# A change to a kernel

A Trainium2 kernel in Tile for eight cores. Each change is traced through the code before it is run; then its result is given, and at the end why.

## The inputs

From the reference program:

~~~python
D_MODEL = 1024
BATCH = 1
SEQ = 1024
DEPTH = 1
H_A = 4
DK_A = 128
DV_A = 128
W_A = H_A * DV_A
CONV_W = 4
CHUNK = 64
H_B = 4
R_KV = 128
DV_B = 128
W_B = H_B * DV_B
H_IDX = 8
D_IDX = 64
TOPK_MAX = 256
Q_BLOCK = 128
N_BUCKETS = 32
MAX_EXACT = 16
MAX_DIST = 128
EPS = 1e-6
SPLITS = (3 * W_A, W_A, H_A, H_A, H_B * R_KV, R_KV, W_B, H_IDX * D_IDX, D_IDX, H_IDX)
SPLIT_OFFSETS = (3072 // 2, 2048, 2052, 2056, 2568, 2696, 3208, 3720, 3784)
D_IN = 3792
kernel_name = 'hybrid_gdn_dsa_parallel_heads'
_drawn_inputs = setup_float32
def setup_float32(seed: int = 0) -> dict:
    key = jax.random.key(0)
    ks = jax.random.split(key, 16)
    nrm = jax.random.normal
    x = nrm(ks[0], (BATCH, SEQ, D_MODEL), jnp.float32)
    c = nrm(ks[1], (BATCH, D_MODEL), jnp.float32)
    w_ada = nrm(ks[2], (DEPTH, D_MODEL, 3 * D_MODEL), jnp.float32) * (0.5 * D_MODEL ** -0.5)
    b_ada = 0.01 * nrm(ks[3], (DEPTH, 3 * D_MODEL), jnp.float32)
    g_pre = 1.0 + 0.05 * nrm(ks[4], (DEPTH, D_MODEL), jnp.float32)
    w_in = nrm(ks[5], (DEPTH, D_MODEL, D_IN), jnp.float32) * (D_MODEL ** -0.5)
    conv_w = nrm(ks[6], (DEPTH, CONV_W, 3 * W_A), jnp.float32) * (CONV_W ** -0.5)
    a_log = jnp.log(jax.random.uniform(ks[7], (DEPTH, H_A), jnp.float32, 1.0, 16.0))
    dt = jnp.exp(jax.random.uniform(ks[8], (DEPTH, H_A), jnp.float32, math.log(1e-3), math.log(1e-1)))
    dt_bias = dt + jnp.log(-jnp.expm1(-dt))
    g_gdn = 1.0 + 0.05 * nrm(ks[9], (DEPTH, DV_A), jnp.float32)
    g_kv = 1.0 + 0.05 * nrm(ks[10], (DEPTH, R_KV), jnp.float32)
    w_uv = nrm(ks[11], (DEPTH, H_B, R_KV, DV_B), jnp.float32) * (R_KV ** -0.5)
    rel_bias = 0.5 * nrm(ks[12], (N_BUCKETS, H_B), jnp.float32)
    w_out = nrm(ks[13], (DEPTH, W_A + W_B, D_MODEL), jnp.float32) * ((W_A + W_B) ** -0.5)
    g_post = 1.0 + 0.05 * nrm(ks[14], (DEPTH, D_MODEL), jnp.float32)
    return {'x': x, 'c': c, 'w_ada': w_ada, 'b_ada': b_ada, 'g_pre': g_pre, 'w_in': w_in,
            'conv_w': conv_w, 'a_log': a_log, 'dt_bias': dt_bias, 'g_gdn': g_gdn, 'g_kv': g_kv,
            'w_uv': w_uv, 'rel_bias': rel_bias, 'w_out': w_out, 'g_post': g_post}
def setup_float32(seed=0):
    import zlib
    import numpy as np
    out = dict(_drawn_inputs(seed))
    spreads = {}
    factors = {'b_ada': 4.551, 'g_gdn': 3.967, 'g_kv': 7.648, 'rel_bias': 4.409, 'g_post': 3.984}
    for name, (base, spread) in spreads.items():
        noise = np.random.default_rng([zlib.crc32(name.encode()), seed]).standard_normal(out[name].shape)
        drawn = base * np.exp(spread * noise) if base else spread * noise
        out[name] = __import__('jax').numpy.asarray(drawn.astype(out[name].dtype))
    for name, factor in factors.items():
        out[name] = (out[name] * factor).astype(out[name].dtype)
    return out
def setup_inputs():
    return {k: jnp.asarray(v).astype(jnp.bfloat16) for k, v in setup_float32(0).items()}
~~~

## The kernel

This version passes the check below. Parts that the changes do not touch are left out, as marked.

~~~python
import math
import numpy as np
import ml_dtypes
import concourse.bass as bass
import concourse.tile as tile
from concourse import mybir
from concourse.replica_groups import get_cc_xor_peer_info
from concourse.kernels.custom_comms.mesh import tile_mesh_allgather_device, tile_mesh_alltoall_device
F = mybir.dt.float32
B = mybir.dt.bfloat16
A = mybir.AluOpType
AF = mybir.ActivationFunctionType
X = mybir.AxisListType.X
GROUPS = [list(range(8))]
EPS = 1e-6
NB = 11
BIG = 1.0e30
def input_shard_spec():
    return {
        "w_ada": (None, None, ("core_a", "core_b", "hbm")),
        "b_ada": (None, ("core_a", "core_b", "hbm")),
    }
def _bucket_onehot():
    d = 1023 - np.arange(2048)
    n = np.maximum(d, 0)
    nf = np.maximum(n, 1).astype(np.float32)
    large = 16 + (np.log(nf / np.float32(16)) / np.float32(math.log(128 / 16)) * np.float32(16)).astype(np.int32)
    large = np.minimum(large, 31)
    b = np.where(n < 16, n, large)
    oh = np.zeros((32, 2048), np.float32)
    oh[b, np.arange(2048)] = (d >= 0)
    return oh
def _consts():
# ... lines 34 to 40 left out
    for b in (1, 2, 4, 8, 16, 32, 64):
        cols.append(((c // (2 * b) == r // (2 * b)) & (c // b % 2 == 1) & (r // b % 2 == 0)) * (-1.0 if b == 1 else 1.0))
    b = 1
    cols.append(((c // (2 * b) == r // (2 * b)) & (r // b % 2 == 1) & (c // b % 2 == 0)) * -1.0)
# ... lines 45 to 48 left out
def kernel(tc, ins, outs):
    nc = tc.nc
    V, S, G, PE, SP = nc.vector, nc.scalar, nc.gpsimd, nc.tensor, nc.sync
# ... lines 52 to 60 left out
    cap_d = nc.inline_tensor(np.stack([cap, flag], 1), name="rowcap")
    w = 0.49 * 2.0 ** -np.arange(1, NB + 1)
    i9 = np.concatenate([np.arange(9), np.stack([-w, w], 1).reshape(-1)])
    i9 = np.tile(i9.astype(np.float32)[None, :], (128, 1))
    i9_d = nc.inline_tensor(i9, name="iota9")
    pid = SP.partition_id()
    with (
# ... lines 68 to 70 left out
        tc.tile_pool(name="dr", bufs=1, space=bass.MemoryType.DRAM) as dr,
        tc.manual_schedule(engines={mybir.EngineType.SP, mybir.EngineType.PE, mybir.EngineType.Activation, mybir.EngineType.DVE, mybir.EngineType.Pool}),
    ):
        def st(shape, dt, name, tag=None):
            return sb.tile(shape, dt, name=name, tag=tag or name)
        def wt(shape, dt, name, bufs=2, tag=None):
            return wk.tile(shape, dt, name=name, tag=tag or name, bufs=bufs)
        def pa(name, shape=(128, 512), dt=F):
            return ps.tile(list(shape), dt, name=name, tag="pa", bufs=2)
        def pb(name, shape=(128, 1024), dt=F):
            return ps.tile(list(shape), dt, name=name, tag="pb", bufs=2)
        def pc(name, shape=(128, 512), dt=F):
            return ps.tile(list(shape), dt, name=name, tag="pc", bufs=2)
        def after(inst, *deps):
            for d in deps:
                tc.add_manual_dep(inst.ins, d.ins.name, mybir.DependencyInfo(mybir.DependencyClass.Sync, mybir.DependencyReason.DATA), reason="load order")
            return inst
        def behind(dep, inst):
            tc.add_manual_dep(inst.ins, dep.ins.name, mybir.DependencyInfo(mybir.DependencyClass.NoSync, mybir.DependencyReason.DATA), reason="issue order")
            return inst
        def mm(o, l, r, start=True, stop=True, **kw):
            return PE.matmul(o, l, r, start=start, stop=stop, **kw)
        def bc(ap, shape):
            return ap.broadcast_to(shape)
        warm = st([128, 1], F, "warm")
        V.memset(warm[:], 0.0)
        rows = st([64, 128], B, "rows")
        cb = st([128, 18, 128], B, "cb")
        cbv = cb_d[:].rearrange("p (m c) -> p m c", c=128)
        SP.dma_start(out=rows[0:8, :], in_=ins["c"].rearrange("o (k p) -> (o k) p", p=128))
        S.dma_start(out=cb[:, 0, :], in_=cbv[:, 0, :])
        wada = st([128, 8, 384], B, "wada", tag="u6")
        SP.dma_start(out=wada[:], in_=ins["w_ada"][0].rearrange("(k p) c -> p k c", p=128))
        S.activation(out=warm[:], in_=warm[:], func=AF.Silu)
        bada = st([1, 384], B, "bada")
        SP.dma_start(out=bada[:], in_=ins["b_ada"][:, :])
        xr = st([128, 1024], B, "xr")
        SP.dma_start(out=xr[:], in_=ins["x"][0][bass.ds(pid * 128, 128), :])
        xh = st([3, 1024], B, "xh")
        hoff = (pid * 128 + 1021) % 1024
        SP.dma_start(out=xh[:], in_=ins["x"][0][bass.ds(hoff, 3), :])
        SP.dma_start(out=rows[8:16, :], in_=ins["g_pre"].rearrange("o (k p) -> (o k) p", p=128))
        SP.dma_start(out=rows[16:64, :], in_=ins["conv_w"][0].rearrange("j (t p) -> (j t) p", p=128))
        capt = st([128, 2], F, "capt")
        SP.dma_start(out=capt[:], in_=cap_d[bass.ds(pid * 128, 128), :])
        gkv = st([128, 128], B, "gkv")
        SP.dma_start(out=gkv[:], in_=ins["g_kv"].broadcast_to([128, 128]))
        ohw = st([32, 1152], B, "ohw", tag="smask")
        SP.dma_start(out=ohw[:], in_=oh_d[:, bass.ds(896 - pid * 128, 1152)])
        relb = st([32, 4], B, "relb")
        SP.dma_start(out=relb[:], in_=ins["rel_bias"][:, :])
        ident = cb[:, 0, :]
        MS, MI, ML = cb[:, 4, :], cb[:, 5, :], cb[:, 6, :]
# ... lines 124 to 131 left out
        def rsqrt(o, ms, n):
            G.tensor_tensor(out=o, in0=ms, in1=nhalf[0:ms.shape[0], 0:n], op=A.pow)
        pt = ps.tile([128, 64], B, name="rowsT", tag="pa", bufs=2)
        PE.transpose(pt[:, 0:8], rows[0:8, :], ident[0:8, 0:8])
        cgw = st([128, 64], F, "cgw")
        V.tensor_copy(out=cgw[:, 0:8], in_=pt[:, 0:8])
        cs = st([128, 8], F, "cs")
        S.activation(out=cs[:], in_=cgw[:, 0:8], func=AF.Silu)
        chl = st([128, 8, 2], B, "chl")
        V.tensor_copy(out=chl[:, :, 0], in_=cs[:])
        V.tensor_tensor(out=chl[:, :, 1], in0=cs[:], in1=chl[:, :, 0], op=A.subtract)
        pm = pa("pm")
        for i in range(3):
            for k in range(8):
# ... lines 146 to 148 left out
        ss = st([128, 1], F, "ss")
        S.activation(out=junk[:], in_=xr[:], func=AF.Square, accum_out=ss[:])
        V.tensor_scalar(out=ss[:], in0=ss[:], scalar1=1.0 / 1024, scalar2=EPS, op0=A.mult, op1=A.add)
        rstd = st([128, 1], F, "rstd")
# ... lines 153 to 162 left out
        ssh = st([3, 1], F, "ssh")
        S.activation(out=junk[0:3, :], in_=xh[:], func=AF.Square, accum_out=ssh[:])
        fsb = st([4, 1152], B, "fsb", tag="KC")
        V.tensor_scalar(out=ssh[:], in0=ssh[:], scalar1=1.0 / 1024, scalar2=EPS, op0=A.mult, op1=A.add)
# ... lines 167 to 170 left out
        V.tensor_copy(out=rhi[:], in_=rstd[:])
        rlo = st([128, 1], F, "rlo")
        V.tensor_tensor(out=rlo[:], in0=rstd[:], in1=rhi[:], op=A.subtract)
# ... lines 174 to 176 left out
        V.tensor_scalar(out=dhi[:], in0=ident, scalar1=rstd[:], scalar2=None, op0=A.mult)
        i_dlo = V.tensor_scalar(out=dlo[:], in0=ident, scalar1=rlo[:], scalar2=None, op0=A.mult)
        V.tensor_scalar(out=dh3[:], in0=cb[0:3, 0, 0:4], scalar1=rsth[:], scalar2=None, op0=A.mult)
        ptc = ps.tile([128, 64], B, name="convT", tag="pa", bufs=2)
        PE.transpose(ptc[:], rows[:], ident[0:64, 0:64])
        V.tensor_copy(out=cgw[:, 8:64], in_=ptc[:, 8:64])
        diag = st([128, 48, 128], B, "diag", tag="dg12")
        def mkdiag(i):
            e = V if i < 32 else G
            i = 12 * (i % 4) + (i // 4 + 4) % 12
            return e.tensor_scalar(out=diag[:, i, :], in0=ident, scalar1=cgw[:, 16 + i:17 + i], scalar2=None, op0=A.mult)
        V.scalar_tensor_tensor(out=gsc[:], in0=mflat[:, 8:16], scalar=1.0, in1=cgw[:, 8:16], op0=A.add, op1=A.mult)
        after(SP.dma_start(out=wI[:, :, 512:584], in_=w_in[:, :, 3720:3792]), i_mod)
        SP.dma_start(out=wI[:, :, 584:592], in_=w_in[:, :, 2048:2056])
        tri = st([128, 128], F, "tri")
        SP.dma_start(out=tri[:], in_=tri_d[:, :])
        dtb = st([128, 4], B, "dtb")
        SP.dma_start(out=dtb[:], in_=ins["dt_bias"].broadcast_to([128, 4]))
        alog = st([128, 4], B, "alog")
        SP.dma_start(out=alog[:], in_=ins["a_log"].broadcast_to([128, 4]))
        SP.dma_start(out=wG[:, :, 512:1024], in_=w_in[:, :, 512:1024])
        SP.dma_start(out=wI[:, :, 0:512], in_=w_in[:, :, 3208:3720])
        SP.dma_start(out=cb[:, 1:18, :], in_=cbv[:, 1:18, :])
# ... lines 200 to 203 left out
        for k in range(8):
            if k % 4 < 2:
                pxs.append((pb if k < 4 else pa)("px", (128, 256)))
            o = pxs[2 * (k // 4) + k % 2][:, k % 4 // 2 * 128:k % 4 // 2 * 128 + 128]
            mm(o, xr[:, k * 128:k * 128 + 128], dhi[:], True, False)
# ... lines 209 to 212 left out
        def hrow(k):
            src = pxs[2 * (k // 4) + k % 2][:, k % 4 // 2 * 128:k % 4 // 2 * 128 + 128]
            if k % 2 == 0:
                V.tensor_scalar(out=h32[:, k, :], in0=src, scalar1=gsc[:, k:k + 1], scalar2=mflat[:, k:k + 1], op0=A.mult, op1=A.add)
            else:
                S.activation(out=h32[:, k, :], in_=src, func=AF.Identity, scale=gsc[:, k:k + 1], bias=mflat[:, k:k + 1])
        def hhl(k):
            S.copy(out=hhi[:, k - 1:k + 1, 4:132], in_=h32[:, k - 1:k + 1, :])
            V.tensor_tensor(out=hlo[:, k - 1:k + 1, :], in0=h32[:, k - 1:k + 1, :], in1=hhi[:, k - 1:k + 1, 4:132], op=A.subtract)
        for k in (0, 1, 2, 3):
# ... lines 223 to 231 left out
        G.tensor_copy(out=wik2[:, :, 0:64], in_=wI[:, :, 512:576])
        i_wik = G.tensor_copy(out=wik2[:, :, 64:128], in_=wI[:, :, 512:576])
        def qdiags():
            for t in range(4):
                G.tensor_tensor(out=diag[:].rearrange("p (j t) c -> p j t c", j=4)[:, :, t, :], in0=bc(ident[:, None, :], [128, 4, 128]), in1=bc(cgw[:, 16:64].rearrange("p (j t) -> p j t", j=4)[:, :, t:t + 1], [128, 4, 128]), op=A.mult)
        hh = st([128, 8, 4], F, "hh")
        V.tensor_tensor(out=hh[:], in0=pxh[:, 0:32].rearrange("p (k t) -> p k t", t=4), in1=bc(gsc[:, :, None], [128, 8, 4]), op=A.mult)
        V.tensor_tensor(out=hh[:], in0=hh[:], in1=bc(mflat[:, 0:8, None], [128, 8, 4]), op=A.add)
        V.memset(hhi[:, :, 0:1], 0.0)
        V.tensor_scalar(out=hhi[:, :, 1:4], in0=hh[:, :, 0:3], scalar1=capt[:, 1:2], scalar2=None, op0=A.mult)
        for i in range(16):
            mkdiag(i)
        S.activation(out=warm[:], in_=warm[:], func=AF.Exp)
        payi = st([128, 128], B, "payi")
        payc = st([128, 256], B, "payc")
# ... lines 247 to 257 left out
        for i in range(3):
            pf = (pa, pb, pb)[i]("pf")
            mm(pf[0:4, 0:384], relb[:], ohw[:, 384 * i:384 * i + 384], True, True)
            pfs.append(pf)
        hiT = st([128, 128], B, "hiT")
        S.copy(out=hiT[:], in_=pik[:, 0:128])
        ba = st([128, 8], F, "ba")
        V.tensor_copy(out=ba[:], in_=piw[:, 8:16])
        V.tensor_copy(out=payi[0:64, :], in_=hiT[0:64, :])
        i_payi = V.tensor_tensor(out=payi[64:128, :], in0=pik[64:128, 0:128], in1=hiT[64:128, :], op=A.subtract)
        after(SP.dma_start(out=wG[:, :, 1024:1536], in_=w_in[:, :, 1024:1536]), i_payi)
        SP.dma_start(out=wG[:, :, 0:512], in_=w_in[:, :, 0:512])
        KI = st([128, 8, 128], B, "KI")
        tile_mesh_allgather_device(tc, KI[:], payi[:], "R p f -> S p R f", replica_groups=GROUPS)
        SP.dma_start(out=wR[:, :, 1032:1160], in_=w_in[:, :, 2568:2696])
        SP.dma_start(out=wR[:, :, 520:1032], in_=w_in[:, :, 2056:2568])
        caus = st([128, 1024], B, "caus")
        SP.dma_start(out=caus[:], in_=ca_d[:, bass.ds(896 - pid * 128, 1024)])
        iota9 = st([128, 9 + 2 * NB], F, "iota9")
        SP.dma_start(out=iota9[:], in_=i9_d[:, :])
        za = st([128, 4], F, "za")
        V.tensor_tensor(out=za[:], in0=ba[:, 4:8], in1=dtb[:], op=A.add)
        zab = st([128, 4], F, "zab")
        V.tensor_reduce(out=zab[:], in_=za[:, :, None], axis=X, op=A.max, apply_absolute_value=True)
        iw = st([128, 8], F, "iw")
        V.tensor_scalar(out=iw[:], in0=piw[:, 0:8], scalar1=float(8 ** -0.5 * 64 ** -0.5), scalar2=None, op0=A.mult)
        for i in range(16, 24):
            mkdiag(i)
        ea = st([128, 4], F, "ea")
        for i in range(3):
            pf = pfs[i]
            S.copy(out=fsb[:, 384 * i:384 * i + 384], in_=pf[0:4, 0:384])
        S.activation(out=ea[:], in_=alog[:], func=AF.Exp)
        S.activation(out=zab[:], in_=zab[:], func=AF.Exp, scale=-1.0)
        btan = st([128, 4], F, "btan")
        S.activation(out=btan[:], in_=ba[:, 0:4], func=AF.Exp, scale=-1.0)
        S.activation(out=zab[:], in_=zab[:], func=AF.Ln, bias=1.0)
        S.activation(out=warm[:], in_=warm[:], func=AF.Silu)
        V.scalar_tensor_tensor(out=za[:], in0=za[:], scalar=0.0, in1=zab[:], op0=A.max, op1=A.add)
        gg = st([128, 4], F, "gg")
        V.scalar_tensor_tensor(out=gg[:], in0=za[:], scalar=-1.0, in1=ea[:], op0=A.mult, op1=A.mult)
        beta = st([128, 4], F, "beta")
        V.tensor_scalar(out=btan[:], in0=btan[:], scalar1=1.0, scalar2=None, op0=A.add)
# ... lines 301 to 304 left out
        def proj(sl):
            if sl % 4 == 0:
                pus[0] = pb("pu")
            tt = (sl + 4) % 12
            o = pus[0][:, 256 * (sl % 4):256 * (sl % 4) + 132]
            for k in range(8):
                mm(o, wG[:, k, 128 * tt:128 * tt + 128], hhi[:, k, :], k == 0, k == 7)
            if sl % 4 == 3:
                (S.copy if sl > 3 else V.tensor_copy)(out=uT[:, sl - 3:sl + 1, :], in_=pus[0][:].rearrange("p (t c) -> p t c", c=256)[:, :, 0:132])
        def conv(sl):
            if sl % 4 == 0:
                pus[1] = pb("pcv")
            for j in range(4):
                mm(pus[1][:, 128 * (sl % 4):128 * (sl % 4) + 128], uT[:, sl, 1 + j:129 + j], diag[:, 12 * j + (sl + 4) % 12, :], j == 0, j == 3)
            if sl % 4 == 3:
                S.activation(out=y[:, sl - 3:sl + 1, :].rearrange("p a b -> p (a b)"), in_=pus[1][:, 0:512], func=AF.Silu)
        iqh = st([128, 512], B, "iqh")
        iql = st([128, 512], B, "iql")
        Q1 = st([128, 2, 2, 256], B, "Q1")
        Q2 = st([128, 2, 2, 256], B, "Q2")
        def rsq2(o, ms):
            G.tensor_scalar(out=o, in0=ms, scalar1=EPS, scalar2=None, op0=A.add)
            rsqrt(o, o, ms.shape[1])
        def iqmm(u):
            piq = pc("piq")
            for t in range(2):
                for k in range(8):
                    w = wI[:, k, 256 * u + 128 * t:256 * u + 128 * t + 128]
                    mm(piq[:, 128 * t:128 * t + 128], w, hhi[:, k, 4:132], k == 0, False)
                    mm(piq[:, 128 * t:128 * t + 128], w, hlo[:, k, :], False, k == 7)
            return piq
        def iqsplit(u, piq):
            S.copy(out=iqh[:, 256 * u:256 * u + 256], in_=piq[:, 0:256])
            V.tensor_tensor(out=iql[:, 256 * u:256 * u + 256], in0=piq[:, 0:256], in1=iqh[:, 256 * u:256 * u + 256], op=A.subtract)
        def iqstack(u):
            sel = pb("sel")
            cs_ = slice(256 * u, 256 * u + 256)
            mm(sel[:, 0:256], cb[:, 16, :], iqh[:, cs_])
            mm(sel[:, 256:512], cb[:, 17, :], iqh[:, cs_])
            mm(sel[:, 512:768], cb[:, 16, :], iql[:, cs_])
            mm(sel[:, 768:1024], cb[:, 17, :], iql[:, cs_])
            S.copy(out=Q1[:, u, :, :].rearrange("p a b -> p (a b)"), in_=sel[:, 0:512])
            V.tensor_copy(out=Q2[:, u, :, :].rearrange("p a b -> p (a b)"), in_=sel[:, 512:1024])
        acct = st([128, 1024], F, "acct", tag="gp")
        ups = {}
        r2 = st([128, 2, 1024], F, "r2", tag="wI")
        def umm(i):
            t, c = i // 2, i % 2
            pp2 = ups[i] = pb("pe")
            tl = slice(128 * (t % 2), 128 * (t % 2) + 128)
            for o in range(2):
                po = pp2[:, 512 * o:512 * o + 512]
                mm(po, Q1[:, t // 2, o, tl], KI[:, 4 * c:4 * c + 4, :], True, False)
                mm(po, Q2[:, t // 2, o, tl], KI[:, 4 * c:4 * c + 4, :], False, True)
        def urelu(i):
            r = ups[i, "r"] = (wt([128, 1024], F, "relu", 2)[:] if i % 2 else r2[:, i // 2 % 2, :])
            S.activation(out=r, in_=ups[i][:], func=AF.Relu)
        def uadd(i, o):
            t, c = i // 2, i % 2
            r, a, h = ups[i, "r"], acct[:, 512 * c:512 * c + 512], 2 * t + o
            if h == 0:
                V.tensor_scalar(out=a, in0=r[:, 0:512], scalar1=iw[:, 0:1], scalar2=None, op0=A.mult)
            else:
                V.scalar_tensor_tensor(out=a, in0=r[:, 512 * o:512 * o + 512], scalar=iw[:, h:h + 1], in1=a, op0=A.mult, op1=A.add)
        def uadds(i):
            for o in range(2):
                uadd(i, o)
                uadd(i + 1, o)
        def uhalf(i):
            umm(i)
            urelu(i)
        for sl in range(4):
            proj(sl)
        for i in range(24, 32):
            mkdiag(i)
        ssq = st([128, 8], F, "ssq")
        rqk = st([128, 8], F, "rqk")
        fac = st([128, 5, 4], F, "fac")
        qkb = st([128, 3, 4, 128], B, "qkb")
        kv = st([128, 4, 256], B, "kv")
        kg = st([128, 4, 128], B, "kg")
        dg = st([128, 4, 128], B, "dg")
        T3 = st([128, 3, 4, 128], B, "T3")
        junk3 = st([128, 128], B, "junk3")
        def norms(y0, c0):
            for i in range(4):
                if i < 2 or y0 == 8:
                    S.activation(out=junk2[:], in_=y[:, y0 + i, :], func=AF.Square, accum_out=ssq[:, c0 + i:c0 + i + 1])
                else:
                    V.tensor_tensor_reduce(out=junk3[:], in0=y[:, y0 + i, :], in1=y[:, y0 + i, :], scale=1.0, scalar=0.0, op0=A.mult, op1=A.add, accum_out=ssq[:, c0 + i:c0 + i + 1])
            rsq2(rqk[:, c0:c0 + 4], ssq[:, c0:c0 + 4])
        def flip(i, e):
            ptt = pa("ptt", (128, 4, 128), B)
            for h in range(4):
                PE.transpose(ptt[:, h, :], qkb[:, i, h, :], ident)
            (S.copy if e == "S" else V.tensor_copy)(out=T3[:, i, :, :], in_=ptt[:])
        iqsplit(0, iqmm(0))
        for sl in range(4):
            conv(sl)
        norms(0, 4)
        pg = pa("pg")
        for h in range(4):
            mm(pg[:, 128 * h:128 * h + 128], bc(gg[:, h:h + 1], [128, 128]), tri[:], True, True)
        pgc = pa("pgc")
        mm(pgc[:, 0:4], tri[:], gg[:], True, True)
        iqstack(0)
        piq1 = iqmm(1)
        gc = st([128, 8], F, "gc")
        V.tensor_copy(out=gc[:, 0:4], in_=pgc[:, 0:4])
        V.tensor_copy(out=gc[:, 4:8], in_=pg[:].rearrange("p (h j) -> p h j", h=4)[:, :, 127])
        d1 = wt([128, 4, 128], F, "d1", 1, tag="tht")
        V.tensor_tensor(out=d1[:], in0=pg[:].rearrange("p (h j) -> p h j", h=4), in1=bc(gc[:, 0:4, None], [128, 4, 128]), op=A.subtract)
        ngc = st([128, 8], F, "ngc")
        V.tensor_tensor(out=ngc[:, 0:4], in0=gc[:, 4:8], in1=gc[:, 0:4], op=A.subtract)
        egl = st([128, 8], F, "egl")
        S.activation(out=egl[:], in_=gc[:], func=AF.Exp)
        S.copy(out=iqh[:, 256:512], in_=piq1[:, 0:256])
        S.activation(out=d1[:], in_=d1[:], func=AF.Abs)
        e1 = st([128, 4, 128], B, "e1")
        S.activation(out=e1[:], in_=d1[:], func=AF.Exp, scale=-1.0)
        ekg = st([128, 4], F, "ekg")
        S.activation(out=ekg[:], in_=ngc[:, 0:4], func=AF.Exp)
        V.tensor_tensor(out=fac[:, 1, :], in0=rqk[:, 4:8], in1=beta[:], op=A.mult)
        for h in range(4):
            V.tensor_scalar(out=qkb[:, 1, h, :], in0=y[:, h, :], scalar1=rqk[:, 4 + h:5 + h], scalar2=None, op0=A.mult)
        for h in range(4):
            V.tensor_scalar(out=qkb[:, 2, h, :], in0=y[:, h, :], scalar1=fac[:, 1, h:h + 1], scalar2=None, op0=A.mult)
        V.tensor_tensor(out=iql[:, 256:512], in0=piq1[:, 0:256], in1=iqh[:, 256:512], op=A.subtract)
        umm(0)
# ... lines 434 to 437 left out
        G.tensor_copy(out=ghl[:, 0, :], in_=mflat[:, 16:24])
        G.tensor_tensor(out=ghl[:, 1, :], in0=mflat[:, 16:24], in1=ghl[:, 0, :], op=A.subtract)
        gp = st([128, 1024], F, "gp", tag="h32")
        gdr = dr.tile([8, 128], F, name="gdr")
        grow = st([8, 128], F, "grow", tag="xh")
        def gates():
            pgt = pb("pgt")
            for j in range(2):
                mm(pgt[0:8, 0:128], ghl[:, j, :], ident, j == 0, j == 1)
            S.copy(out=grow[:], in_=pgt[0:8, 0:128])
            SP.dma_start(out=gdr[:], in_=grow[:])
            ga = gdr[:]
            SP.dma_start(out=gp[:], in_=bass.AP(ga.tensor, ga.offset, [[0, 128], [1, 1024]]))
        EU = st([128, 4, 256], B, "EU")
        EL = st([128, 4, 128], B, "EL")
        EY = st([128, 4, 128], B, "EY")
# ... lines 454 to 456 left out
        G.tensor_tensor(out=EU[:, :, 0:128], in0=e1[:], in1=bc(cb[:, 4, None, :], [128, 4, 128]), op=A.mult)
        pl = pa("pl")
        for h in range(4):
            mm(pl[:, 128 * h:128 * h + 128], T3[:, 2, h, :], T3[:, 1, h, :])
        pu1 = pa("pu1")
        for h in range(4):
            mm(pu1[:, 128 * h:128 * h + 128], T3[:, 1, h, :], T3[:, 2, h, :])
        urelu(0)
        S.activation(out=warm[:], in_=warm[:], func=AF.Silu)
        umm(1)
        Tms, Yms = [], []
        UA = st([128, 4, 256], B, "UA")
# ... lines 469 to 472 left out
        V.tensor_tensor(out=T4, in0=fourh(pl), in1=EL[:], op=A.mult)
        V.tensor_tensor(out=Um[:, 0, :, :], in0=fourh(pu1), in1=E0[:], op=A.mult)
        V.tensor_tensor(out=T4, in0=T4, in1=idb, op=A.add)
# ... lines 476 to 478 left out
        V.tensor_tensor(out=Y4, in0=fourh(pu1), in1=EY[:], op=A.mult)
        G.tensor_tensor(out=Y4, in0=Y4, in1=idb, op=A.add)
# ... lines 481 to 487 left out
        V.tensor_tensor(out=UA[:, :, 0:128], in0=pu1[:].rearrange("p (h c) -> p h c", h=4), in1=EU[:, :, 0:128], op=A.mult)
        V.tensor_tensor(out=fac[:, 2, :], in0=fac[:, 1, :], in1=egl[:, 0:4], op=A.mult)
        V.tensor_tensor(out=fac[:, 3, :], in0=rqk[:, 4:8], in1=ekg[:], op=A.mult)
        for lv in range(1, 6):
            (V if lv < 3 else G).tensor_tensor(out=Um[:, lv, :, :], in0=UA[:, :, 0:128], in1=bc(cb[:, 8 + lv, None, :], [128, 4, 128]), op=A.mult)
        dgl = st([128, 4, 128], B, "dgl")
        def gscale(o, i_, f):
            G.tensor_tensor(out=o, in0=i_, in1=bc(f[:, :, None], [128, 4, 128]), op=A.mult)
        def attnmask():
            G.tensor_tensor(out=EU[:, :, 128:256], in0=e1[:], in1=bc(MI[:, None, :], [128, 4, 128]), op=A.mult)
        KC = st([128, 8, 256], B, "KC")
        bias = st([128, 4, 1024], B, "bias")
        fdr = dr.tile([4, 1152], B, name="fdr")
# ... lines 501 to 504 left out
        def ckv1():
            pck = pb("pck")
            for k in range(8):
                mm(pck[:, 0:128], hhi[:, k, 4:132], wR[:, k, 1032:1160], k == 0, k == 7)
            S.activation(out=junk2[:], in_=pck[:, 0:128], func=AF.Square, scale=float(128 ** -0.5), accum_out=ckss[:])
            S.copy(out=ckraw[:], in_=pck[:, 0:128])
            rsq2(ckr[:], ckss[:])
        def ckv2():
            V.scalar_tensor_tensor(out=payc[:, 0:128], in0=ckraw[:], scalar=ckr[:], in1=gkv[:], op0=A.mult, op1=A.mult)
            pct = ps.tile([128, 128], B, name="pct", tag="pb", bufs=2)
            PE.transpose(pct[:], payc[:, 0:128], ident)
            S.copy(out=payc[:, 128:256], in_=pct[:])
            tile_mesh_allgather_device(tc, KC[:], payc[:], "R p f -> S p R f", replica_groups=GROUPS)
        def moreloads():
            SP.dma_start(out=fdr[:], in_=fsb[:])
            SP.dma_start(out=bias[:], in_=bass.AP(fap.tensor, fap.offset, [[1, 128], [1152, 4], [1, 1024]]))
            SP.dma_start(out=wR[:, :, 0:512], in_=w_in[:, :, 1536:2048])
            SP.dma_start(out=wR[:, :, 1160:1672], in_=w_in[:, :, 2696:3208])
            SP.dma_start(out=ggdn[:], in_=ins["g_gdn"].broadcast_to([128, 128]))
            SP.dma_start(out=gpost[:], in_=ins["g_post"].broadcast_to([128, 1024]))
            SP.dma_start(out=wuv[:], in_=ins["w_uv"][0].rearrange("h r d -> r h d"))
        ggdn = st([128, 128], B, "ggdn")
        gpost = st([128, 1024], B, "gpost")
        wuv = st([128, 4, 128], B, "wuv")
        qbT = st([128, 512], B, "qbT")
        pqs = {}
        def qb(t):
            if t == 0:
                pqs[0] = pb("pqb")
            for k in range(8):
                mm(pqs[0][:, 128 * t:128 * t + 128], wR[:, k, 520 + 128 * t:648 + 128 * t], hhi[:, k, 4:132], k == 0, k == 7)
            if t == 3:
                S.mul(out=qbT[:], in_=pqs[0][:, 0:512], mul=float(128 ** -0.5))
        zA = st([128, 4, 128], F, "za_")
        zB = st([128, 4, 128], F, "zb_")
        def zproj(j, part):
            c0 = (0, 1160)[j]
            if part == 0:
                pqs[1] = (pb, pa)[j]("pz", (128, 512))
            o = pqs[1][:]
            for k in range(2 * part, 2 * part + 2):
                mm(o, hhi[:, k, 4:132], wR[:, k, c0:c0 + 512], k == 0, k == 7)
        def qprep():
            ptt = pa("ptt", (128, 4, 128), B)
            for h in range(4):
                PE.transpose(ptt[:, h, :], y[:, 8 + h, :], ident)
            S.copy(out=T3[:, 0, :, :], in_=ptt[:])
        def attn():
            pua = pa("pua")
            for h in range(4):
                mm(pua[:, 128 * h:128 * h + 128], T3[:, 1, h, :], T3[:, 0, h, :])
            S.copy(out=qkb[:, 1, :, :], in_=pua[:].rearrange("p (h c) -> p h c", h=4))
            G.tensor_tensor(out=UA[:, :, 128:256], in0=qkb[:, 1, :, :], in1=EU[:, :, 128:256], op=A.mult)
        QT = st([128, 4, 128], B, "QT")
        def qread():
            pq = pc("pq")
            for h in range(4):
                o = pq[:, 128 * h:128 * h + 128]
                mm(o, y[:, 8 + h, :], dg[:, h, :], True, False)
                mm(o, wn[:, h, :], UA[:, h, 128:256], False, True)
            S.copy(out=QT[:].rearrange("p a b -> p (a b)"), in_=pq[:])
        def kvprep():
            gscale(kv[:, :, 128:256], y[:, 4:8, :], beta[:])
        def dgprep():
            gscale(kg[:], y[:, 0:4, :], fac[:, 3, :])
            gscale(kv[:, :, 0:128], y[:, 0:4, :], fac[:, 2, :])
        wout = st([128, 8, 1024], B, "wout", tag="wG")
        wov = ins["w_out"][0].rearrange("(k p) c -> p k c", p=128)
        R = st([128, 4], F, "R")
        rec = st([128, 1], F, "rec")
        sbf = st([128, 1024], B, "sbf", tag="sbf")
        sshf = st([128, 1024], F, "sshf", tag="sshf")
        cnt = st([128, 1], F, "cnt")
        smask = st([128, 1024], B, "smask", tag="smask")
        mids = [0.0]
        def rowmax():
            for c in range(2):
                V.tensor_reduce(out=R[:, c:c + 1], in_=acct[:, 512 * c:512 * c + 512], axis=X, op=A.max, apply_absolute_value=True)
            V.tensor_tensor(out=R[:, 2:3], in0=R[:, 0:1], in1=R[:, 1:2], op=A.max)
            V.tensor_scalar(out=R[:, 3:4], in0=R[:, 2:3], scalar1=1e-30, scalar2=1.0 / 0.49, op0=A.max, op1=A.mult)
            V.reciprocal(rec[:], R[:, 3:4])
            V.scalar_tensor_tensor(out=sbf[:], in0=acct[:], scalar=rec[:], in1=caus[:], op0=A.mult, op1=A.add)
        def shift():
            G.tensor_tensor(out=sshf[:], in0=acct[:], in1=bc(R[:, 2:3], [128, 1024]), op=A.add)
            G.tensor_tensor(out=sshf[:], in0=sshf[:], in1=caus[:], op=A.add)
        def bisect(i):
            mid = mids[0]
            V.tensor_scalar(out=junk[:], in0=sbf[:], scalar1=mid if i == 0 else mid[:], scalar2=-256.5, op0=A.is_ge, op1=A.add, accum_out=cnt[:])
            st_ = iota9[:, 9 + 2 * i:11 + 2 * i]
            if i < NB - 1:
                if i > 0:
                    ab = wt([128, 2], F, "ab")
                    V.tensor_tensor(out=ab[:], in0=bc(mid[:], [128, 2]), in1=st_, op=A.add)
                else:
                    ab = st_
                lo_, hi_ = ab[:, 0:1], ab[:, 1:2]
            else:
                ab = wt([128, 2], F, "ab")
                V.tensor_tensor(out=ab[:, 1:2], in0=mid[:], in1=iota9[:, 9 + 2 * i - 1:10 + 2 * i - 1], op=A.add)
                lo_, hi_ = mid[:], ab[:, 1:2]
            m2 = wt([128, 1], F, "mid")
            V.tensor_scalar(out=m2[:], in0=cnt[:], scalar1=lo_, scalar2=hi_, op0=A.max, op1=A.min)
            mids[0] = m2
        def topfinish():
            hi = mids[0]
            V.tensor_scalar(out=junk[:], in0=sbf[:], scalar1=hi[:], scalar2=0.0, op0=A.is_ge, op1=A.add, accum_out=cnt[:])
            top = st([128, 9], F, "top")
            cand = st([128, 1024], F, "cand", tag="gp")
            V.scalar_tensor_tensor(out=cand[:], in0=sbf[:], scalar=hi[:], in1=sshf[:], op0=A.is_lt, op1=A.mult)
            V.max(out=top[:, 1:9], in_=cand[:])
            V.tensor_scalar(out=top[:, 0:1], in0=top[:, 1:2], scalar1=float(1.0 + 2.0 ** -23), scalar2=None, op0=A.mult)
            m = st([128, 1], F, "m")
            V.tensor_scalar(out=m[:], in0=cnt[:], scalar1=-1.0, scalar2=256.0, op0=A.mult, op1=A.add)
            V.tensor_scalar(out=m[:], in0=m[:], scalar1=8.0, scalar2=0.0, op0=A.min, op1=A.max)
            thr = st([128, 1], F, "thr")
            sel9 = st([128, 9], F, "sel9")
            V.scalar_tensor_tensor(out=sel9[:], in0=iota9[:, 0:9], scalar=m[:], in1=top[:], op0=A.is_equal, op1=A.mult, accum_out=thr[:])
            V.tensor_scalar(out=thr[:], in0=thr[:], scalar1=capt[:, 0:1], scalar2=-1e29, op0=A.min, op1=A.max)
            V.tensor_scalar(out=smask[:], in0=sshf[:], scalar1=thr[:], scalar2=-BIG, op0=A.is_lt, op1=A.mult)
        L = lambda f, *a: (lambda: f(*a))
        fills = [
# ... lines 626 to 628 left out
            [L(proj, 6), L(proj, 7), L(gates)], [L(conv, 4), L(conv, 5), L(conv, 6), L(conv, 7), L(kvprep), L(shift), L(gscale, dg[:], idb, egl[:, 0:4])],
            [L(bisect, 0), L(qb, 0)], [L(ckv2), L(qb, 1)],
            [L(bisect, 1), L(qb, 2)], [],
        ]
        pend = [None, None]
        for lv in range(6):
            for g in range(2):
                pp = (pa, pc)[g]("pp", (128, 256))
                for h in range(2):
                    mm(pp[:, 128 * h:128 * h + 128], Um[:, lv, 2 * g + h, :], Tms[g][:, h, :])
# ... lines 639 to 643 left out
            for g in range(2):
                pk = (pa, pc)[g]
                Tm, Ym, Pm = Tms[g], Yms[g], pend[g]
                if lv < 5:
                    T2 = wt([128, 2, 128], B, "Tm", 4)
                    pt2 = pk("pt2", (128, 256))
                    for h in range(2):
                        o = pt2[:, 128 * h:128 * h + 128]
                        mm(o, ident, Tm[:, h, :], True, False)
                        mm(o, Ym[:, h, :], Pm[:, h, :], False, True)
                    S.copy(out=T2[:].rearrange("p a b -> p (a b)"), in_=pt2[:])
                    Tms[g] = T2
                Y2 = wt([128, 2, 128], B, "Ym", 4)
                py = pk("py", (128, 256))
                for h in range(2):
                    o = py[:, 128 * h:128 * h + 128]
                    mm(o, ident, Ym[:, h, :], True, False)
                    mm(o, Pm[:, h, :], Ym[:, h, :], False, True)
                S.copy(out=Y2[:].rearrange("p a b -> p (a b)"), in_=py[:])
                Yms[g] = Y2
            for f in fills[2 * lv + 1]:
# ... lines 665 to 667 left out
        for g in range(2):
            pw = pa("pw")
            for hh_ in range(2):
                mm(pw[:, 256 * hh_:256 * hh_ + 256], Yms[g][:, hh_, :], kv[:, 2 * g + hh_, :])
            pv = pw[:].rearrange("p (h c) -> p h c", h=2)
            S.mul(out=wn[:, 2 * g:2 * g + 2, :], in_=pv[:, :, 0:128], mul=-1.0)
            S.copy(out=uu[:, 2 * g:2 * g + 2, :], in_=pv[:, :, 128:256])
        qb(3)
        bisect(2)
        bisect(3)
        sA = st([128, 8, 192], B, "sA")
        pMt = pa("pMt")
        for h in range(4):
            o = pMt[:, 128 * h:128 * h + 128]
            mm(o, ident, dgl[:, h, :], True, False)
            mm(o, wn[:, h, :], kg[:, h, :], False, True)
        pB = pa("pB")
        for h in range(4):
            mm(pB[:, 128 * h:128 * h + 128], kg[:, h, :], uu[:, h, :])
        sA2 = sA[:].rearrange("p (h t) c -> p h t c", t=2)
        S.copy(out=sA2[:, :, :, 0:128], in_=bc(pMt[:].rearrange("p (h c) -> p h c", h=4)[:, :, None, :], [128, 4, 2, 128]))
        S.copy(out=sA[:, :, 128:192], in_=pB[:].rearrange("p (d c) -> p d c", d=8))
        rA = st([128, 8, 192], B, "rA")
        tile_mesh_alltoall_device(tc, rA[:], sA[:], replica_groups=GROUPS)
        G.tensor_tensor(out=gp[:], in0=gp[:], in1=gpost[:], op=A.mult)
        for sl in range(8, 12):
            proj(sl)
        for i in range(4):
            zproj(0, i)
        lgs = {}
        def logits(h, cs=(0, 1)):
            if 0 in cs:
                lgs[h] = pb("lg")
            lg = lgs[h]
            for c in cs:
                o = lg[:, 512 * c:512 * c + 512]
                mm(o, qbT[:, 128 * h:128 * h + 128], KC[:, 4 * c:4 * c + 4, 128:256], True, False)
                mm(o, cb[:, 15, :], bias[:, h, 512 * c:512 * c + 512], False, True)
        sS = st([128, 8, 64], B, "sS")
        V.memset(sS[:, 0, :], 0.0)
        bisect(4)
        i_sc = S.copy(out=sS[:, 1, :], in_=rA[:, 0, 128:192])
        S.activation(out=zA[:].rearrange("p a b -> p (a b)"), in_=pqs[1][:], func=AF.Silu)
        G.tensor_tensor(out=zA[:], in0=zA[:], in1=bc(ggdn[:, None, :], [128, 4, 128]), op=A.mult)
        after(SP.dma_start(out=wout[:, 0:4, :], in_=wov[:, 0:4, :]), i_sc)
        for n in range(1, 7):
            pS = pc("pS")
            mm(pS[:, 0:64], ident, rA[:, n, 128:192], True, False)
            mm(pS[:, 0:64], rA[:, n, 0:128], sS[:, n, :], False, True)
            S.copy(out=sS[:, n + 1, :], in_=pS[:, 0:64])
            if n < 5:
                conv(n + 7)
                zproj(1, n - 1)
        rS = st([128, 8, 64], B, "rS")
        tile_mesh_alltoall_device(tc, rS[:], sS[:], replica_groups=GROUPS)
        qprep()
        sq = st([128, 4, 128], B, "sq", tag="sq")
        G.tensor_tensor(out=sq[:], in0=T3[:, 0, :, :], in1=T3[:, 0, :, :], op=A.mult)
        S.activation(out=zB[:].rearrange("p a b -> p (a b)"), in_=pqs[1][:], func=AF.Silu)
        logits(0, [0])
        attn()
        logits(0, [1])
        logits(1)
        pn = pa("pn")
        for h in range(4):
            mm(pn[:, h:h + 1], sq[:, h, :], ones[:, 0:1])
        S.activation(out=warm[:], in_=warm[:], func=AF.Exp)
        S.copy(out=ssq[:, 0:4], in_=pn[:, 0:4])
        rsq2(rqk[:, 0:4], ssq[:, 0:4])
        G.tensor_scalar(out=fac[:, 0, :], in0=rqk[:, 0:4], scalar1=float(128 ** -0.5), scalar2=None, op0=A.mult)
        G.tensor_tensor(out=fac[:, 4, :], in0=fac[:, 0, :], in1=fac[:, 0, :], op=A.mult)
        for i in range(5, NB):
            bisect(i)
        topfinish()
        rmx = st([128, 4], F, "rmx")
        nrm = st([128, 4], F, "nrm")
        rsm = st([128, 4], F, "rsm")
        rin = st([128, 4], F, "rin")
        ob = st([128, 8, 128], B, "ob")
        oT = st([128, 512], B, "oT")
        oTT = st([128, 8, 128], B, "oTT")
        PTs = wt([128, 2, 8, 128], B, "PTs", 2, tag="relu")
        PX = [wt([128, 2, 1024], B, "PX0", 2, tag="relu"), st([128, 2, 1024], B, "PX1", tag="gp")]
        PT3 = st([128, 8, 128], B, "PT3", tag="sbf")
        jms = st([128, 4, 1024], F, "jms", tag="wR")
        def rowmx(h):
            jm = jms[:, h, :]
            V.tensor_tensor_reduce(out=jm, in0=lgs[h][:], in1=smask[:], scale=-1.0, scalar=2.0 * BIG, op0=A.add, op1=A.min, accum_out=nrm[:, h:h + 1])
        def softmax(h):
            jm = jms[:, h, :]
            S.activation(out=PX[h // 2][:, h % 2, :], in_=jm, func=AF.Exp, scale=-1.0, bias=nrm[:, h:h + 1], accum_out=rsm[:, h:h + 1])
        def flipP(h):
            P, PT = PX[h // 2][:, h % 2, :], (PT3[:] if h == 3 else PTs[:, h % 2, :, :])
            ptp = pc("ptp", (128, 8, 128), B)
            for n in range(8):
                PE.transpose(ptp[:, n, :], P[:, 128 * n:128 * n + 128], ident)
            (S.copy if h == 2 else V.tensor_copy)(out=PT, in_=ptp[:])
        def av(h):
            PT = PT3[:] if h == 3 else PTs[:, h % 2, :, :]
            po2 = (pb if h == 1 else pa)("po2", (128, 256))
            for n in range(8):
                mm(po2[:, 0:128], KC[:, n, 0:128], PT[:, n, :], n == 0, n == 7)
            (S.copy if h > 0 else V.tensor_copy)(out=oT[:, 128 * h:128 * h + 128], in_=po2[:, 0:128])
            V.reciprocal(rin[:, h:h + 1], rsm[:, h:h + 1])
            lgs[h] = po2
        def uv(h):
            po2 = lgs[h]
            mm(po2[:, 128:256], oT[:, 128 * h:128 * h + 128], wuv[:, h, :])
            V.scalar_tensor_tensor(out=ob[:, 4 + h, :], in0=po2[:, 128:256], scalar=rin[:, h:h + 1], in1=zB[:, h, :], op0=A.mult, op1=A.mult)
        def delta():
            po_ = pa("po_")[:]
            for h in range(4):
                o = po_[:, 128 * h:128 * h + 128]
                mm(o, UA[:, h, 128:256], uu[:, h, :], True, False)
                i_po = mm(o, QT[:, h, :], rS[:, 2 * h:2 * h + 2, :], False, True)
            after(SP.dma_start(out=wout[:, 4:8, :], in_=wov[:, 4:8, :]), i_po)
            lgs["o"] = po_
        def delta0():
            po_ = lgs["o"]
            so = wt([128, 4, 128], F, "d1", 1, tag="tht")
            S.activation(out=so[:].rearrange("p a b -> p (a b)"), in_=po_, func=AF.Square, scale=float(128 ** -0.5))
            lgs["s"] = so
        def delta1():
            V.tensor_reduce(out=oss[:], in_=lgs["s"][:], axis=X, op=A.add)
            G.tensor_tensor(out=oss[:], in0=oss[:], in1=fac[:, 4, :], op=A.mult)
            rsq2(ors[:], oss[:])
            G.tensor_tensor(out=ors[:], in0=ors[:], in1=fac[:, 0, :], op=A.mult)
        def delta2():
            po_ = lgs["o"]
            for h in range(4):
                V.scalar_tensor_tensor(out=ob[:, h, :], in0=po_[:, 128 * h:128 * h + 128], scalar=ors[:, h:h + 1], in1=zA[:, h, :], op0=A.mult, op1=A.mult)
        def flipO(k0, n):
            ptt = pc("ptt2", (128, n, 128), B)
            for k in range(n):
                PE.transpose(ptt[:, k, :], ob[:, k0 + k, :], ident)
            (S.copy if n > 1 else V.tensor_copy)(out=oTT[:, k0:k0 + n, :], in_=ptt[:])
        pmx = []
        def mix(c, ks):
            if len(pmx) <= c:
                pmx.append(pb("pmx%d" % c)[:, 0:512])
            for k in ks:
                mm(pmx[c], oTT[:, k, :], wout[:, k, 512 * c:512 * c + 512], k == 0, k == 7)
        oss = st([128, 4], F, "oss")
        ors = st([128, 4], F, "ors")
        rowmx(0)
        softmax(0)
        logits(2)
        qread()
        rowmx(1)
        logits(3)
        delta()
        softmax(1)
        delta0()
        rowmx(2)
        rowmx(3)
        delta1()
        softmax(2)
        flipP(0)
        flipP(1)
        softmax(3)
        av(0)
        flipP(2)
        uv(0)
        av(1)
        delta2()
        flipP(3)
        av(2)
        uv(1)
        flipO(0, 4)
        av(3)
        flipO(4, 1)
        uv(2)
        mix(0, range(4))
        flipO(5, 1)
        uv(3)
        mix(1, range(4))
        flipO(6, 1)
        flipO(7, 1)
        for c in range(2):
            mix(c, range(4, 8))
        spans = [(1, 2), (2, 4), (4, 8)]
        tags = [("u6", "gp"), ("uT", "Q1"), ("dg12", "wI")]
        land = [[st([128, b_ - a_, 512], B, "land%d%d" % (g, c), tag=tags[g][c]) for c in range(2)] for g, (a_, b_) in enumerate(spans)]
        for g in range(3):
            for c in range(2):
                G.memset(land[g][c][:], 0.0)
        mss = st([128, 4], F, "mss")
        mg = st([128, 1024], F, "mg", tag="sshf")
        mgate = lambda c: V.tensor_tensor(out=mg[:, 512 * c:512 * c + 512], in0=pmx[c], in1=gp[:, 512 * c:512 * c + 512], op=A.mult)
        for c in range(2):
            S.activation(out=junk[:, 0:512], in_=pmx[c], func=AF.Square, scale=1.0 / 32, accum_out=mss[:, c:c + 1])
        mgate(0)
        V.tensor_scalar(out=mss[:, 2:3], in0=mss[:, 0:1], scalar1=mss[:, 1:2], scalar2=EPS, op0=A.add, op1=A.add)
        mrs = st([128, 1], F, "mrs")
        rsqrt(mrs[:], mss[:, 2:3], 1)
        mgate(1)
        ov = out[0].rearrange("(r p) d -> p r d", p=128)
        fbs = [st([128, 512], B, "fb%d" % c) for c in range(2)]
        cols = [slice(0, 512), slice(512, 1024)]
        for c in range(2):
            n = (256, 512)[c]
            for q in range(0, 512, n):
                V.scalar_tensor_tensor(out=fbs[c][:, q:q + n], in0=mg[:, 512 * c + q:512 * c + q + n], scalar=mrs[:], in1=xr[:, 512 * c + q:512 * c + q + n], op0=A.mult, op1=A.add)
        with tc.collective(replica_groups=GROUPS, shared_outs=[t[:] for ts in land for t in ts], sems=6) as cc:
            for arm in tc.SwitchCoreId([mybir.EngineType.Pool], n=128):
                r = arm.logical % 8
                if r:
                    g = (r > 1) + (r > 3)
                    to = get_cc_xor_peer_info(arm.logical, r, node_id_4=arm.node_id_4)
                    for c in range(2):
                        for q in range(0, 512, (256, 512)[c]):
                            cc.remote_dma(land[g][c][:, r - spans[g][0], q:q + (256, 512)[c]], fbs[c][:, q:q + (256, 512)[c]], remote_sem=cc.sems[2 * g + c], pid=to.peer_pid, routing_id=to.peer_routing_id, dma_engine_mask=to.peer_dma_mask)
                else:
                    cc.wait_entry_barrier(synchronizes=[])
                    inc = [get_cc_xor_peer_info(arm.logical + q, q, node_id_4=arm.node_id_4).peer_dma_mask.bit_count() for q in range(8)]
                    for g, (a_, b_) in enumerate(spans):
                        for c in range(2):
                            cc.wait_inc(cc.sems[2 * g + c], (2, 1)[c] * sum(inc[a_:b_]), acquire=[land[g][c][:]])
        for c in range(2):
            (S if c else SP).dma_start(out=ov[:, 0, cols[c]], in_=fbs[c][:])
        for g, (a_, b_) in enumerate(spans):
            for c in range(2):
                (S if c else SP).dma_start(out=ov[:, a_:b_, cols[c]], in_=land[g][c][:])
~~~

## The check

Each version is built for the chip and then run in the instruction-level simulator with its race detector on. The run must end, and the outputs must be finite and agree with the reference within bounds. A version can fail by a data race, a semaphore race, a deadlock, NaN or inf, wrong values, a read of memory that it has not written, or a refusal by the build. The simulator fills memory that was never written with NaN and refuses most reads of bytes that still belong to an earlier tile. Tile gives a tile its slot at its first write; tiles of one tag take their slots in the order in which the code first writes them, while other ready work may be reordered; a deadlock over slots is found when the kernel is built.

## Change 1, to the kernel above

~~~diff
--- before.py
+++ after.py
@@ -548,7 +548,7 @@
             ptt = pa("ptt", (128, 4, 128), B)
             for h in range(4):
                 PE.transpose(ptt[:, h, :], y[:, 8 + h, :], ident)
-            S.copy(out=T3[:, 0, :, :], in_=ptt[:])
+            V.tensor_copy(out=T3[:, 0, :, :], in_=ptt[:])
         def attn():
             pua = pa("pua")
             for h in range(4):
@@ -709,7 +709,7 @@
         i_sc = S.copy(out=sS[:, 1, :], in_=rA[:, 0, 128:192])
         S.activation(out=zA[:].rearrange("p a b -> p (a b)"), in_=pqs[1][:], func=AF.Silu)
         G.tensor_tensor(out=zA[:], in0=zA[:], in1=bc(ggdn[:, None, :], [128, 4, 128]), op=A.mult)
-        after(SP.dma_start(out=wout[:, 0:4, :], in_=wov[:, 0:4, :]), i_sc)
+        after(SP.dma_start(out=wout[:, 4:8, :], in_=wov[:, 4:8, :]), i_sc)
         for n in range(1, 7):
             pS = pc("pS")
             mm(pS[:, 0:64], ident, rA[:, n, 128:192], True, False)
@@ -718,27 +718,23 @@
             if n < 5:
                 conv(n + 7)
                 zproj(1, n - 1)
+            if n == 4:
+                S.activation(out=zB[:].rearrange("p a b -> p (a b)"), in_=pqs[1][:], func=AF.Silu)
         rS = st([128, 8, 64], B, "rS")
         tile_mesh_alltoall_device(tc, rS[:], sS[:], replica_groups=GROUPS)
+        S.activation(out=warm[:], in_=warm[:], func=AF.Exp)
+        for i in range(5, NB):
+            bisect(i)
+        topfinish()
         qprep()
         sq = st([128, 4, 128], B, "sq", tag="sq")
         G.tensor_tensor(out=sq[:], in0=T3[:, 0, :, :], in1=T3[:, 0, :, :], op=A.mult)
-        S.activation(out=zB[:].rearrange("p a b -> p (a b)"), in_=pqs[1][:], func=AF.Silu)
-        logits(0, [0])
+        logits(0)
         attn()
-        logits(0, [1])
         logits(1)
         pn = pa("pn")
         for h in range(4):
             mm(pn[:, h:h + 1], sq[:, h, :], ones[:, 0:1])
-        S.activation(out=warm[:], in_=warm[:], func=AF.Exp)
-        S.copy(out=ssq[:, 0:4], in_=pn[:, 0:4])
-        rsq2(rqk[:, 0:4], ssq[:, 0:4])
-        G.tensor_scalar(out=fac[:, 0, :], in0=rqk[:, 0:4], scalar1=float(128 ** -0.5), scalar2=None, op0=A.mult)
-        G.tensor_tensor(out=fac[:, 4, :], in0=fac[:, 0, :], in1=fac[:, 0, :], op=A.mult)
-        for i in range(5, NB):
-            bisect(i)
-        topfinish()
         rmx = st([128, 4], F, "rmx")
         nrm = st([128, 4], F, "nrm")
         rsm = st([128, 4], F, "rsm")
@@ -764,7 +760,7 @@
             (S.copy if h == 2 else V.tensor_copy)(out=PT, in_=ptp[:])
         def av(h):
             PT = PT3[:] if h == 3 else PTs[:, h % 2, :, :]
-            po2 = (pb if h == 1 else pa)("po2", (128, 256))
+            po2 = (pb if h & 1 else pa)("po2", (128, 256))
             for n in range(8):
                 mm(po2[:, 0:128], KC[:, n, 0:128], PT[:, n, :], n == 0, n == 7)
             (S.copy if h > 0 else V.tensor_copy)(out=oT[:, 128 * h:128 * h + 128], in_=po2[:, 0:128])
@@ -780,7 +776,7 @@
                 o = po_[:, 128 * h:128 * h + 128]
                 mm(o, UA[:, h, 128:256], uu[:, h, :], True, False)
                 i_po = mm(o, QT[:, h, :], rS[:, 2 * h:2 * h + 2, :], False, True)
-            after(SP.dma_start(out=wout[:, 4:8, :], in_=wov[:, 4:8, :]), i_po)
+            after(SP.dma_start(out=wout[:, 0:4, :], in_=wov[:, 0:4, :]), i_po)
             lgs["o"] = po_
         def delta0():
             po_ = lgs["o"]
@@ -806,45 +802,55 @@
             if len(pmx) <= c:
                 pmx.append(pb("pmx%d" % c)[:, 0:512])
             for k in ks:
-                mm(pmx[c], oTT[:, k, :], wout[:, k, 512 * c:512 * c + 512], k == 0, k == 7)
+                mm(pmx[c], oTT[:, k, :], wout[:, k, 512 * c:512 * c + 512], k == 4, k == 3)
         oss = st([128, 4], F, "oss")
         ors = st([128, 4], F, "ors")
         rowmx(0)
         softmax(0)
+        S.copy(out=ssq[:, 0:4], in_=pn[:, 0:4])
+        rsq2(rqk[:, 0:4], ssq[:, 0:4])
+        G.tensor_scalar(out=fac[:, 0, :], in0=rqk[:, 0:4], scalar1=float(128 ** -0.5), scalar2=None, op0=A.mult)
+        G.tensor_tensor(out=fac[:, 4, :], in0=fac[:, 0, :], in1=fac[:, 0, :], op=A.mult)
         logits(2)
-        qread()
         rowmx(1)
-        logits(3)
-        delta()
         softmax(1)
-        delta0()
         rowmx(2)
-        rowmx(3)
-        delta1()
         softmax(2)
         flipP(0)
+        logits(3)
+        rowmx(3)
+        qread()
         flipP(1)
+        av(0)
+        delta()
         softmax(3)
-        av(0)
+        delta0()
         flipP(2)
         uv(0)
+        delta1()
         av(1)
-        delta2()
         flipP(3)
         av(2)
         uv(1)
+        av(3)
+        uv(2)
+        flipO(4, 1)
+        flipO(5, 1)
+        mix(0, [4])
+        uv(3)
+        mix(0, [5])
+        mix(1, [4])
+        flipO(6, 1)
+        mix(1, [5])
+        flipO(7, 1)
+        mix(0, [6])
+        delta2()
+        mix(1, [6])
+        mix(0, [7])
+        mix(1, [7])
         flipO(0, 4)
-        av(3)
-        flipO(4, 1)
-        uv(2)
         mix(0, range(4))
-        flipO(5, 1)
-        uv(3)
         mix(1, range(4))
-        flipO(6, 1)
-        flipO(7, 1)
-        for c in range(2):
-            mix(c, range(4, 8))
         spans = [(1, 2), (2, 4), (4, 8)]
         tags = [("u6", "gp"), ("uT", "Q1"), ("dg12", "wI")]
         land = [[st([128, b_ - a_, 512], B, "land%d%d" % (g, c), tag=tags[g][c]) for c in range(2)] for g, (a_, b_) in enumerate(spans)]
~~~

### Trace

1. The diff, in order.
 - `qprep`: the PSUM-to-`T3[:, 0]` copy moves from ScalarE to VectorE.
 - First `wout` load, behind `i_sc`: rows 4:8 instead of 0:4.
 - `zB` Silu: moves into the scan loop at `n == 4`.
 - `warm` Exp, `bisect(5..10)` and `topfinish` move ahead of `qprep`; `logits(0)` becomes one call.
 - `S.copy(ssq from pn)`, `rsq2`, `fac[:, 0]` and `fac[:, 4]` move behind `softmax(0)`.
 - `av`: h=3 takes tag `pb` instead of `pa`.
 - `delta`: its load is now rows 0:4.
 - `mix`: start at k==4, stop at k==3.
 - Tail: `qread`, `delta`, `delta0..2`, `flipO`, `mix` and `logits(3)` are reordered. No new tile or tag shape appears.

2. `qprep` copy. VectorE may read bf16 from PSUM, and `T3` is in SBUF, so the operands are legal. The readers, `sq` on G and `attn` on PE, come after it in the code. V now runs `topfinish`, then this copy, then `rowmx(0)`. PE runs the `qprep` transposes, `logits(0)`, then `attn`. Could V wait for PE while PE waits for V? The copy needs only the transposes, and these need `y[:, 8:12]` from `conv(11)`'s Silu and a `pa` slot. Neither needs later V work, so there is no cycle.

3. `zB` at `n == 4`. The loop gives `zproj(1, n-1)` for n=1..4, so parts 0, 1, 2, 3 cover k 0..7. At n=1, part 0 rebinds `pqs[1]` to a `pa` tile; at n=4, part 3 issues k=6,7 with stop at k==7, and the Silu line follows in the same trip. It therefore reads a finished sum under the right binding. `zA` read the older binding before the loop. `zB` is first read in `uv(0)`, later.

4. `wout` halves. The first write, rows 4:8, takes the `wG` slot, whose last PE readers are `proj(8..11)`, issued before `i_sc`'s line. Does `mix` read a half before its load? `mix(0, [4])` reads rows 4:8, written behind `i_sc`. Rows 0:4 are written behind `i_po`, and `mix(0, range(4))` comes after `delta()` in the code. Both halves get a writer under the name `wout` before their reads.

5. Moved bisect. `bisect(4)` sets `mids[0]`, and the new place runs i=5..10, as before. At i=5 the table slice is 19:21; at i=10, `NB - 1`, the else branch reads column 28 of 31. `topfinish` needs `sshf`, made by `shift` in `fills`, and writes `cand` under tag `gp` after `acct`'s readers. The next `gp` tile, `PX1`, is first written in `softmax(2)`; `PT3` on tag `sbf` at `flipP(3)`. Both stay behind `topfinish`.

6. Tag `pb`, two slots. First writes in order: `pu`, `pz`, `pcv`, lg0, lg1, lg2, lg3, po2(1), po2(3), pmx0, pmx1.
 - lg0 needs `pz` freed by the `zA` Silu; lg1 needs `pcv` freed by `conv(11)`'s Silu.
 - lg2 needs lg0, whose last reader is `rowmx(0)`, printed earlier. lg3 needs lg1, read by `rowmx(1)`, earlier.
 - po2(1) needs lg2, read by `rowmx(2)`; po2(3) needs lg3, read by `rowmx(3)`, now before `qread`.
 - pmx0 needs po2(1), finished by `uv(1)`, which precedes `mix(0, [4])`.
 - pmx1 needs po2(3), finished by `uv(3)`. The order is `mix(0,[4])`, `uv(3)`, `mix(0,[5])`, `mix(1,[4])`, so the release comes before the request.

7. Tag `pa`, two slots: `pMt`, `pB`, `pz`, `ptt`, `pua`, `pn`, po2(0), `po_`, po2(2).
 - `ptt` needs `pB` copied; `pua` needs `pz` read by the `zB` Silu, now earlier still; `pn` needs `ptt` copied by V.
 - Suspicion: `pn` is read late, so is its slot asked for first? po2(0) takes `pua`'s slot, and `po_` needs `pn` read. `S.copy(out=ssq...)` stands behind `softmax(0)`, far before `delta()`.
 - `po_` lives until `delta2`. Meanwhile po2(2) needs po2(0), ended by `uv(0)`, before `av(2)`. With `av(3)` in `pb`, nobody else asks for a `pa` slot.

8. Tag `pc`, two slots: ptp0, `pq`, ptp1, ptp2, ptp3, flipO 4, 5, 6, 7, then flipO(0,4). Each tile is emptied by a copy written directly after its PE work. ptp1 needs ptp0's V copy, ptp2 needs `pq`'s S copy, and flipO(0,4) needs flipO 6's V copy. All precede the request, so every wait on PE, V or S points backwards in program order.

9. Statistics. `ssq[:, 0:4]`, `rqk[:, 0:4]` and `fac` 0 and 4 are written before `delta1` reads `fac[:, 4, :]` and `fac[:, 0, :]`. G takes only SBUF operands there. `delta2` reads `ors` from `delta1`, `zA`, and `po_`; `delta0` follows `delta`; `qread` precedes `delta` and supplies `QT`.

10. Rotating buffers in attention. `flipP(2)` rewrites `PTs[:, 0]` after `av(0)` is issued, and Tile's tracked WAR edge orders the copy behind the matmuls. `av(1)` reads `PTs[:, 1]` from `flipP(1)`. `av(2)` follows `flipP(2)`, and `av(3)` reads `PT3` after `flipP(3)`. `lgs[h] = po2` overwrites the Python entry only after `rowmx(h)` has used it.

11. `mix` flags. For pmx0 the issue order is k=4,5,6,7, then 0,1,2,3; pmx1 the same. Start at 4 is first and stop at 3 is last, and all eight rows appear once. Does another group clear their bits? The Trainium skill's PSUM page says a `first_mm` matmul clears bits over one 2 KiB bank. Each pmx has its own `pb` tile of two banks and uses only the first; interleaved `uv(3)` and `flipO` write other tiles. So the partial sums survive the interleaving.

12. `oTT` and `ob`: flipO(4), (5), (6), (7) follow `uv(0)`, `uv(1)`, `uv(2)`, `uv(3)`, and each `mix(c,[k])` follows its flip. flipO(0,4) follows `delta2`, and `mix(c, range(4))` comes last. The bodies of omitted lines are not needed for this.

13. Tail. aside, `land` tags `u6`, `gp`, `dg12`, `uT`, `Q1` and `wI` are requested after all readers of their former tiles, `PX1`'s last being `flipP(3)`. `jms` on `wR` is first written at `rowmx(0)`, after `zproj(1,3)`. The collective calls keep their order, so no semaphore changes.

14. Weighing: no fault was found in slots, data order or arithmetic. The riskiest new access is `mix(1,[4])` taking po2(3)'s `pb` slot, closed by `uv(3)` printed before it; next is the late read of `pn`, closed by its copy preceding `delta()`. The forecast is that the version passes.

Verdict before the run: it passes the check (chance of passing: 90 in 100).

### Result

The version passed the check.

## Why change 1 passed

A near version deadlocked:

~~~text
concourse.bass_interp.DeadlockException: Deadlock detected!
Tile pmx1_1502 (needed by I-1503, InstMatmult from kernel.py::92) is waiting for a slot of tag 'pb' of pool 'ps' (bufs=2); all of that tag's slots are held by pmx0_1500, po2_1481.
If the tiles on a line above must be live at the same time, raise bufs= for their tag or give some of them another tag.
Core 0, ins I-1504, InstMatmult from kernel.py::92 deadlocked waiting for instruction I-1503, InstMatmult from kernel.py::92 to start in instruction I-1504
Core 0, ins I-1505, InstTensorScalarPtr from kernel.py::772 deadlocked waiting for instruction I-1504, InstMatmult from kernel.py::92 to complete in instruction I-1505
[cut]
~~~

From that version to this one:

~~~diff
--- before.py
+++ after.py
@@ -710,5 +710,5 @@
         S.activation(out=zA[:].rearrange("p a b -> p (a b)"), in_=pqs[1][:], func=AF.Silu)
         G.tensor_tensor(out=zA[:], in0=zA[:], in1=bc(ggdn[:, None, :], [128, 4, 128]), op=A.mult)
-        after(SP.dma_start(out=wout[:, 0:4, :], in_=wov[:, 0:4, :]), i_sc)
+        after(SP.dma_start(out=wout[:, 4:8, :], in_=wov[:, 4:8, :]), i_sc)
         for n in range(1, 7):
             pS = pc("pS")
@@ -777,5 +777,5 @@
                 mm(o, UA[:, h, 128:256], uu[:, h, :], True, False)
                 i_po = mm(o, QT[:, h, :], rS[:, 2 * h:2 * h + 2, :], False, True)
-            after(SP.dma_start(out=wout[:, 4:8, :], in_=wov[:, 4:8, :]), i_po)
+            after(SP.dma_start(out=wout[:, 0:4, :], in_=wov[:, 0:4, :]), i_po)
             lgs["o"] = po_
         def delta0():
@@ -838,7 +838,7 @@
         flipO(5, 1)
         mix(0, [4])
-        mix(1, [4])
         uv(3)
         mix(0, [5])
+        mix(1, [4])
         flipO(6, 1)
         mix(1, [5])
~~~

The tight place is tag `pb`, which has two slots. After the logits tiles its first writes come in the order po2(1), po2(3), pmx0, pmx1, because `av` now uses `(pb if h & 1 else pa)`. So pmx0 takes po2(1)'s slot, and pmx1 must take po2(3)'s.

That slot is free only after `uv(3)`. Its `mm(po2[:, 128:256], ...)` writes the tile once more, and its `V.scalar_tensor_tensor(out=ob[:, 4 + h, :], ...)` is the last reader. Here `uv(3)` stands before `mix(1, [4])`, the first write of pmx1, so the wait points at earlier PE and V work.

The near version had `mix(1, [4])` ahead of `uv(3)`. Its message says that pmx1_1502 waits for a `pb` slot while pmx0_1500 and po2_1481 hold both; po2_1481 is likely po2(3). I-1504, likely the `uv(3)` matmul, waits for I-1503 to start. I-1505, likely the VectorE read that would release the slot, waits for I-1504. That is a cycle.

The rule comes from the message and the check's text: a tile waits at its first write for a slot of its tag. PE keeps the written order here, as the message's I-1504 waiting on I-1503 shows.

On a chip. No chip run of this version is shown, and a pass in the simulator leaves that open.

The trace in hindsight. The forecast was right. Step 6 decided it: it listed the `pb` first writes, paired pmx1 with po2(3), and gave the order "`mix(0,[4])`, `uv(3)`, `mix(0,[5])`, `mix(1,[4])`". Step 14 named the same access as the riskiest, and the near version's message names that very pair of tiles.

The pass settles the questions of steps 7 and 8 about the `pa` and `pc` slots, which are decided when the kernel is built, and the doubt of step 11 about the k=4 start, that one for the simulator only. Steps 4 and 13 rest partly on left-out lines, where `wG`, `wR`, `wI` and `uT` are first allocated.

To carry over. When matmuls on one in-order engine are interleaved over a two-slot PSUM tag, list that tag's first writes, pair each tile with the one whose slot it takes, and check that the older tile's last use, including any later matmul into it, is written before the new tile's first write.
